# A change to a kernel

A Trainium2 kernel in raw Bass. Each change is traced through the code before it is run; then its result is given, and at the end why.

## The inputs

From the reference program:

~~~python
D_MODEL = 1024
BATCH = 1
SEQ = 128
DEPTH = 1
DEC_BATCH = 1
DEC_SEQ = 256
PAST_LEN = 128
GRID_W = 64
POOL_WIDTH = 512
POOL_GROUPS = 4
POOL_GROUP_DIM = POOL_WIDTH // POOL_GROUPS
POOL_WINDOWS = (2, 4, 8, 16)
MLSTM_HEADS = 4
MLSTM_HEAD_DIM = 128
MLSTM_WIDTH = MLSTM_HEADS * MLSTM_HEAD_DIM
MIX_WIDTH = POOL_WIDTH + MLSTM_WIDTH
N_DIR = 2
GATE_COLS = N_DIR * 2 * MLSTM_HEADS
IN_COLS = POOL_WIDTH + 4 * MLSTM_WIDTH + GATE_COLS
CHUNK = 64
N_EXPERTS = 64
TOP_K = 6
N_EXPERT_GROUPS = 8
TOPK_GROUPS = 4
EXPERT_DIM = 256
SHARED_DIM = 256
ROUTED_SCALE = 2.5
N_MOD = 6
EPS = 1e-6
kernel_name = "hybrid_pool_mlstm_moe_flow_step"
_drawn_inputs = setup_inputs
def setup_inputs(seed: int = 0) -> dict:
    key = jax.random.key(seed)
    ks = jax.random.split(key, 26)
    D = D_MODEL
    H, Dh = MLSTM_HEADS, MLSTM_HEAD_DIM
    def nrm(k, shape, s):
        return jax.random.normal(k, shape, jnp.float32) * s
    def gain(k):
        return 1.0 + nrm(k, (DEPTH, D), 0.05)
    b_i = nrm(ks[0], (DEPTH, N_DIR, 1, H), 0.1)
    b_f = 3.0 + 3.0 * jax.random.uniform(ks[1], (DEPTH, N_DIR, 1, H), jnp.float32)
    return {
        "x_prompt": nrm(ks[2], (BATCH, SEQ, D), 1.0),
        "x_sample": nrm(ks[3], (DEC_BATCH, DEC_SEQ, D), 1.0),
        "state_C": nrm(ks[4], (DEC_BATCH, DEPTH, N_DIR, H, Dh, Dh), 0.3),
        "state_n": nrm(ks[5], (DEC_BATCH, DEPTH, N_DIR, H, Dh), 0.3),
        "state_m": nrm(ks[6], (DEC_BATCH, DEPTH, N_DIR, H), 1.0),
        "c": nrm(ks[7], (DEC_BATCH, D), 1.0),
        "c_ctx": nrm(ks[8], (D,), 1.0),
        "w_ada": nrm(ks[9], (DEPTH, D, N_MOD * D), 0.5 * D ** -0.5),
        "b_ada": nrm(ks[10], (DEPTH, N_MOD * D), 0.1),
        "g_pre_mix": gain(ks[11]),
        "w_in": nrm(ks[12], (DEPTH, D, IN_COLS), D ** -0.5),
        "b_gate": jnp.concatenate([b_i, b_f], axis=2),
        "w_pool": nrm(ks[13], (DEPTH, POOL_GROUPS, POOL_GROUP_DIM, POOL_GROUP_DIM), POOL_GROUP_DIM ** -0.5),
        "pool_scale": 1.0 + nrm(ks[14], (DEPTH, POOL_WIDTH), 0.1),
        "w_out": nrm(ks[15], (DEPTH, MIX_WIDTH, D), MIX_WIDTH ** -0.5),
        "g_post_mix": gain(ks[16]),
        "g_pre_ffn": gain(ks[17]),
        "w_router": nrm(ks[18], (DEPTH, D, N_EXPERTS), D ** -0.5),
        "b_router": nrm(ks[19], (DEPTH, N_EXPERTS), 0.01),
        "w_expert_gu": nrm(ks[20], (DEPTH, N_EXPERTS, D, 2 * EXPERT_DIM), D ** -0.5),
        "w_expert_down": nrm(ks[21], (DEPTH, N_EXPERTS, EXPERT_DIM, D), EXPERT_DIM ** -0.5),
        "w_shared_gu": nrm(ks[22], (DEPTH, D, 2 * SHARED_DIM), D ** -0.5),
        "w_shared_down": nrm(ks[23], (DEPTH, SHARED_DIM, D), SHARED_DIM ** -0.5),
        "g_post_ffn": gain(ks[24]),
    }
def setup_inputs(seed=0):
    import zlib
    import numpy as np
    out = dict(_drawn_inputs(seed))
    spreads = {}
    factors = {'g_post_ffn': 4.048}
    for name, (base, spread) in spreads.items():
        noise = np.random.default_rng([zlib.crc32(name.encode()), seed]).standard_normal(out[name].shape)
        drawn = base * np.exp(spread * noise) if base else spread * noise
        out[name] = __import__('jax').numpy.asarray(drawn.astype(out[name].dtype))
    for name, factor in factors.items():
        out[name] = (out[name] * factor).astype(out[name].dtype)
    return out
~~~

## The kernel

This version passes the check below. Parts that the changes do not touch are left out, as marked.

~~~python
from contextlib import ExitStack
import numpy as np
import concourse.bass as bass
from concourse import mybir
P = 128
D = 1024
NC = D // P
T_CTX, T_LAT = 128, 256
T = T_CTX + T_LAT
NT = T // P
GRID_W = 64
WINDOWS = (2, 4, 8, 16)
H = 4
DH = 128
DV = DH + 1
MW = H * DH
# ... lines 17 to 32 left out
FIXED = 5
TRIPLES = 3
# ... lines 35 to 47 left out
def plan():
    three = list(range(FIXED, FIXED + TRIPLES))
# ... lines 50 to 68 left out
    for g in groups:
        first, made = 0, []
# ... lines 71 to 77 left out
PLAN = plan()
# ... lines 79 to 119 left out
AX = mybir.AxisListType
C_IDENT = 0
# ... lines 122 to 160 left out
    def add(self, instruction):
        instruction.then_inc(self.semaphore, 1)
        self.count = self.count + 1
    def wait(self):
        self.engine.wait_ge(self.semaphore, self.count)
    def link(self, instruction):
        self.add(instruction)
        self.wait()
def build_layer(nc, t_in, t_out):
    with ExitStack() as ctx:
        cursor = [(nc.sbuf_base + 31) // 32 * 32]
        def at(name, shape, offset, dt=F32):
            return nc.alloc_sbuf_tensor_at(name, shape, dt, offset=offset)
# ... lines 174 to 183 left out
        def sem(name):
            return ctx.enter_context(nc.semaphore(name))
# ... lines 186 to 202 left out
        tT_lo = at("tT_lo", [P, NC, T], cursor[0], F32R)
        hT_at = cursor[0]
        hT = place("hT", [P, NC, T])
        w_hi = [at(f"w_hi{k}", [P, NC // 2, MW], tail[k], F32R) for k in range(2)]
        tT_hi = [at(f"tT_hi{k}", [P, NC // 2, T], tail[2 + k], F32R) for k in range(2)]
# ... lines 208 to 217 left out
        part = at("part", [P, NE], cursor[0] + 2560)
# ... lines 219 to 231 left out
        BC = region(24576)
        Z = region(49152)
        w_gu.append(at("w_gu4", [P, NC, 2 * F], Z + 24576))
        w_dn.append(at("w_dn4", [P, 2, D], Z + 40960))
        assert cursor[0] <= nc.sbuf_usable_end, (cursor[0], nc.sbuf_usable_end)
        ident = const[:, C_IDENT:C_IDENT + P]
# ... lines 238 to 246 left out
        g_t = at("g_t", [36, T], BC + 3072)
# ... lines 248 to 251 left out
        ident_r = at("ident_r", [36, 36], BC + 23552, F32R)
        mx_hi = at("mx_hi", [36, T], BC + 3072, F32R)
# ... lines 254 to 262 stand in the diff
        w_pool = at("w_pool", [P, len(WINDOWS), P], BC + 21248)
        g_nat = at("g_nat", [36, 3, T], BC + 15104)
# ... lines 265 to 272 left out
        onehot_over = at("onehot_over", [P, NT, P], Z + 40960, F32R)
        last_sq = at("last_sq", [P, D], BC)
        last_t = [at("last_t0", [P, D], BC + 4096), at("last_t1", [P, D], Z + 24576), at("last_t2", [P, D], Z + 36864)]
        u_tok = at("u_tok", [P, NT, MW], Z)
        hsum = at("hsum", [P, NT, MW], Z)
        o_tok = at("o_tok", [P, NT, MW], Z + 6144)
        qT = at("qT", [P, H, T], Z + 12288)
        kT = at("kT", [P, H, T], Z + 18432)
        v1 = at("v1", [P, NT, H, DV], Z + 24576)
        k_tok = at("k_tok", [P, MW], Z + 30784)
        poolm = at("poolm", [P, len(WINDOWS), T_CTX + 2 * T_LAT], Z + 32832)
        c0n = at("c0n", [P, 2 * H, DV], Z + 43072)
        gT = at("gT", [P, 3, NT, 2 * H], Z + 47200)
        emT = at("emT", [P, NT, 2 * H], Z + 47488)
        modT = at("modT", [P, 2, NC, 2], Z + 47584)
# ... lines 288 to 294 stand in the diff
        h_lo = at("h_lo", [P, NT, NC, P], Z + 12288, F32R)
        gate_rows = [at("gate_ctx", [P, D], Z + 28672), at("gate_lat", [P, D], Z + 32768)]
        junk = at("junk", [P, D], Z + 36864)
        tn = at("tn", [P, D], Z + 24576)
        hp = at("hp", [P, D], Z + 28672)
# ... lines 300 to 329 left out
        def bank(b, a=0, z=512):
            return psum[:, 512 * b + a:512 * b + z]
        x_in, ct_in, const_in = sem("x_in"), sem("ct_in"), sem("const_in")
        rows_in, gate_in, pool_in = sem("rows_in"), sem("gate_in"), sem("pool_in")
# ... lines 334 to 341 left out
        dve_own, act_own = sem("dve_own"), sem("act_own")
        q_in, sel_ready, ada_part, ada_summed = sem("q_in"), sem("sel_ready"), sem("ada_part"), sem("ada_summed")
# ... lines 344 to 351 stand in the diff
            sem("gT_done"), sem("gT_ready"), sem("em_ready"), sem("ktok_done"), sem("ktok_ready"))
        w_lo_last = sem("w_lo_last")
# ... lines 354 to 391 left out
        def rows_to_dram(engine, m, first, end, semaphore):
            engine.dma_start(mod_dram[m, first:end, :].rearrange("i (j x) -> j i x", j=4), modrow[m:m + 97:32, first:end, :])\
                .then_inc(semaphore, 16)
        def row_from_dram(engine, dst, m, first, semaphore):
            engine.dma_start(dst, mod_dram[m:m + 1, first:first + 2, :].rearrange("m i x -> m (i x)").broadcast_to([P, D]))\
                .then_inc(semaphore, 16)
        w_ada = t_in["w_ada"][0].rearrange("(p c) n -> p c n", c=NC)
        w_in = t_in["w_in"][0].rearrange("(c p) n -> p c n", p=P)
# ... lines 400 to 404 left out
        COL = {"u": 0, "q": MW, "k": 2 * MW, "v": 3 * MW, "o": 4 * MW}
        order = ["a0", "a2", "q", "a1", "a3", "a4", "a5", "k", "v", "a6", "a7", "o", "u", "a8", "a9",
                 "w0", "w1", "a10", "a11", "s"]
        chunk = {name: i for i, name in enumerate(order)}
        PRE = len(order) // PSLOTS
        assert len(order) % PSLOTS == 0 and chunk["s"] % PSLOTS == PSLOTS - 1
# ... lines 411 to 432 left out
        def wait_chunk(engine, name):
            engine.wait_ge(gu_used[chunk[name] % PSLOTS], chunk[name] // PSLOTS + 1)
        def wait_unit(engine, n):
            if n in ends:
                wait_chunk(engine, ends[n])
            else:
                engine.wait_ge(z_done, n + 1 - sum(m < n for m in ends))
# ... lines 440 to 447 left out
        ON_ACT = (3, 7)
# ... lines 449 to 464 left out
        def last_low(engine, first, end, semaphore):
            s = chunk["w1"] % PSLOTS
            engine.wait_ge(w_hi_ready, LAST_HALF + 1)
            engine.tensor_tensor(w_lo[s][:, first:end, :], w_gu[s][:, first:end, :],
                                 w_hi[1][:, first - 4:end - 4, :].bitcast(F32), ALU.subtract).then_inc(semaphore, 1)
        def three(t, out, lhs, rhs, start, stop):
            t.matmul(out, lhs[0], rhs[0], start=start, stop=False)
            t.matmul(out, lhs[0], rhs[1], start=False, stop=False)
            return t.matmul(out, lhs[1], rhs[0], start=False, stop=stop)
# ... lines 474 to 478 left out
        def natural(d, tile):
            if d == 0:
                return slice(P * tile, P * tile + P)
            first = T_CTX - 1 if tile == 0 else T - 1 - P * (tile - 1)
            last = first - P
# ... lines 484 to 509 left out
        HALF = (slice(0, NC // 2), slice(NC // 2, NC))
# ... lines 511 to 515 left out
        def gu_half(s, h):
            return gu_first[s] if h is HALF[0] else gu_in[s]
# ... lines 518 to 535 left out
        def columns_of(b, c):
            first = unit[b][c, 0]
            steps = [unit[b][c, g] - first for g in (1, 2)]
            assert all(unit[b][c, g] == first + sum(d for n, d in enumerate(steps) if g >> n & 1)
# ... lines 540 to 542 left out
            at_bit = [slice(None) if 1 << (4 - n) in steps else first >> (4 - n) & 1 for n in range(5)]
# ... lines 544 to 549 left out
        def _(sp):
# ... lines 551 to 553 left out
            def constants_of_mixer():
# ... lines 555 to 557 left out
                with nc.allow_non_contiguous_dma(reason="a few hundred single values"):
                    sp.dma_start(pool_scale, t_in["pool_scale"][0].rearrange("(g e) -> e g", e=P)).then_inc(pool_in, 16)
                    sp.dma_start(c0n[:, :, DH:DV].rearrange("p r o -> p (r o)"),
# ... lines 561 to 567 stand in the diff
                if i >= PSLOTS:
                    sp.wait_ge(gu_used[s], i // PSLOTS)
                if name == "q" and "q" in issued[turn + 1:]:
# ... lines 571 to 576 left out
                if name == "a6":
# ... lines 578 to 681 left out
            for n in range(2):
                cols = slice(512 * n, 512 * (n + 1))
# ... lines 684 to 688 left out
        def _(a):
            own = Chain(a, act_own)
            a.wait_ge(zeroed, 1)
# ... lines 692 to 694 left out
            a.dma_start(const[:, :], t_in["shape_constants"]).then_inc(const_in, 16)
            own.link(a.activation(sum_sq2[:, 0:1], eps, ACT.Sqrt))
            a.wait_ge(x_in, 16 * NT)
            for i in range(NT):
                own.link(a.activation(hT[:, 0:4, 0:D // 4], x[:, i, :].rearrange("p (a b) -> p a b", a=4), ACT.Square,
                                      accum_out=sum_sq[:, i:i + 1]))
            a.activation(sum_sq, sum_sq, ACT.Sqrt, bias=eps, scale=1.0 / D).then_inc(sq_ready, 1)
            a.wait_ge(ct_in, 32)
            a.activation(scT[:, :, 0:2], ct.rearrange("p m c -> p c m"), ACT.Silu).then_inc(sc_ready, 1)
            def high(k):
                w, half = SPLIT[k]
                i = chunk[w]
                if k == 0:
                    a.wait_ge(q_in, 16)
                else:
                    a.wait_ge(gu_in[i % PSLOTS], 16 * (i // PSLOTS + 1))
                half_free(a, k)
                a.activation(w_hi[half][:, :, :], w_gu[i % PSLOTS][:, 4 * half:4 * half + 4, :], ACT.Copy)\
                    .then_inc(w_hi_ready, 1)
            high(0)
            def shifted(c):
                for m, (lo, hi) in enumerate(((0, T_CTX), (T_CTX, T))):
                    a.activation(hT[:, c, lo:hi], psum[:, T * c + lo:T * c + hi], ACT.Identity,
                                 bias=modT[:, 0, c, m:m + 1], scale=modT[:, 1, c, m:m + 1]).then_inc(h1_act, 1)
            def high_tokens(first, end):
                here = [c for c in range(end) if c in ON_ACT]
                a.wait_ge(h1_dve, 2 * (end - len(here)))
                if here:
                    a.wait_ge(h1_act, 2 * len(here))
                a.activation(tT_hi[first // 4][:, first % 4:end - 4 * (first // 4), :], hT[:, first:end, :], ACT.Copy)\
                    .then_inc(th_ready, 1)
            a.wait_ge(modT_ready, 1)
# ... lines 727 to 729 left out
            high(1)
            a.wait_ge(modT_ready, 2)
# ... lines 732 to 737 stand in the diff
                if w == "q":
                    a.activation(qT[:, i, :], bank(z_bank(n), 0, T), ACT.Copy).then_inc(z_act, 1)
                elif w == "k":
                    a.activation(kT[:, i, :], bank(z_bank(n), 0, T), ACT.Copy, scale=DH ** -0.5).then_inc(z_act, 1)
                elif w == "u":
                    a.activation(u_tok[:, i, :], bank(z_bank(n)), ACT.Copy).then_inc(z_act, 1)
# ... lines 744 to 759 stand in the diff
            for d in range(2):
                a.dma_start(t_out[4][0, 0, d].rearrange("(h o) -> h o", o=1),
                            g_b[32 * d:32 * d + H, T_CTX - 1:T_CTX]).then_inc(m_out, 16)
            a.wait_ge(mod_a_ready, 2)
# ... lines 764 to 769 stand in the diff
            a.activation(emT[:, :, :], gT[:, 1, :, :], ACT.Exp, scale=-1.0).then_inc(em_ready, 1)
            for rows, dst, src in MAXIMA:
                a.activation(mx_hi[rows, dst], g_lf[rows, src], ACT.Copy).then_inc(mxhi_ready, 1)
            high(8)
            for n in range(11, 14):
                z_evac(n)
            own.link(a.activation(sum_sq2[:, 0:1], eps, ACT.Exp))
            high(9)
# ... lines 778 to 784 stand in the diff
            def high_pool():
                a.wait_ge(yp_ready, 3)
                a.activation(tT_hi[0][:, :, :], hT[:, 0:4, :], ACT.Copy).then_inc(th_ready, 1)
            def numerators(n):
# ... lines 789 to 793 left out
                for i in range(1, NT):
                    a.activation(nd[n % 2][:, i, :], bank(7, DV * (i - 1), DV * i), ACT.Copy,
                                 scale=gT[:, 2, i, row:row + 1]).then_inc(nd_ready, 1)
                a.activation(c0n[:, row, :], bank(7, 2 * DV, 3 * DV), ACT.Copy).then_inc(c_ready, 1)
            def exponentials(n):
# ... lines 799 to 802 left out
                a.activation(kw[n % 2][:, :], k_tok[:, DH * h:DH * (h + 1)], ACT.Copy,
                             scale=gT[:, 2, 0, row:row + 1]).then_inc(kw_ready, 1)
                a.wait_ge(masked, n + 1)
                if n >= 2:
                    a.wait_ge(p_ready, n - 1)
                for b, (ks, qs) in enumerate(blocks(d)):
# ... lines 809 to 815 stand in the diff
            a.activation(hT[:, 0, :], bank(6, 0, T), ACT.Copy, scale=pool_scale[:, 0:1]).then_inc(yp_first, 1)
            exponentials(1)
# ... lines 818 to 823 left out
            for i in range(NT):
                a.wait_ge(mT_done, i + 1)
                a.activation(tT_hi[1][:, :, P * i:P * i + P], bank(6 + i % 2).rearrange("p (h t) -> p h t", h=H), ACT.Copy)\
                    .then_inc(mhi_ready, 1)
            def norm_mix(i):
# ... lines 829 to 833 left out
                a.activation(sum_sq[:, i:i + 1], sum_sq[:, i:i + 1], ACT.Sqrt, bias=eps, scale=1.0 / D)\
                    .then_inc(msq, 1)
            def norm_x1(i):
                a.wait_ge(x1_ready, i + 1)
                own.link(a.activation(junk[:, :], x[:, i, :], ACT.Square, accum_out=sum_sq2[:, i:i + 1]))
                a.activation(sum_sq2[:, i:i + 1], sum_sq2[:, i:i + 1], ACT.Sqrt, bias=eps, scale=1.0 / D)\
                    .then_inc(xsq, 1)
            def high_part(i):
                a.wait_ge(hp_ready, i + 1)
                a.activation(h_hi[:, i, :, :], hp[:, :].rearrange("p (q c) -> p c q", c=NC), ACT.Copy).then_inc(hi_ready, 1)
            def h2T_evac(i):
                for half in range(2):
                    a.wait_ge(h2T_done, 2 * i + half + 1)
                    a.activation(hT[:, 4 * half:4 * half + 4, P * i:P * i + P],
                                 bank(2 * i + half).rearrange("p (c t) -> p c t", c=4), ACT.Copy).then_inc(h2T_ready, 1)
# ... lines 849 to 856 left out
            high(12)
            high(13)
# ... lines 859 to 883 left out
            def f_first(i):
                for n in range(2):
                    a.wait_ge(f_done, 2 * i + n + 1)
                    a.activation(f_acc[:, i, 512 * n:512 * (n + 1)], bank(5 + n), ACT.Copy).then_inc(f_added, 1)
# ... lines 888 to 893 left out
            def hgT_evac(b, c):
# ... lines 895 to 902 left out
                a.activation(dst, src, ACT.Copy).then_inc(hgT_ready, 1)
# ... lines 904 to 907 left out
            def y_high(s_last, loads, source=Y):
                a.wait_ge(dn_used[s_last], loads + dn_base(s_last))
                a.activation(y_hi[:, :], bank(source, 0, 1024), ACT.Copy).then_inc(yhi_ready, 1)
            def y_high_halves(s_last, loads, source=Y):
                a.wait_ge(first_half_done, 1)
                a.activation(y_hi[:, 0:512], bank(source), ACT.Copy).then_inc(yhi_ready, 1)
                a.wait_ge(dn_used[s_last], loads + dn_base(s_last))
                a.activation(y_hi[:, 512:1024], bank(source + 1), ACT.Copy).then_inc(yhi_ready, 1)
# ... lines 916 to 942 left out
            def over(jj, q):
                p = jj * 2 + (GROUPS + q)
                loads = jj + (loads_of(2 * q + 1) + 1)
                for n in range(2):
                    a.wait_ge(hgT_done, p * 2 + (NC * NB - 2 * GROUPS + n + 1))
                    a.activation(hgT_over[:, 4 * n:4 * n + 4, :], bank(n).rearrange("p (c s) -> p c s", c=4), ACT.Copy)\
# ... lines 949 to 952 left out
            def squares(i, tile):
                own.link(a.activation(last_sq[:, :], tile, ACT.Square, accum_out=sum_sq[:, i:i + 1]))
                a.activation(sum_sq[:, i:i + 1], sum_sq[:, i:i + 1], ACT.Sqrt, bias=eps, scale=1.0 / D)\
# ... lines 956 to 959 left out
            with a.If(n_pairs < 1):
                a.wait_ge(f_added, FIRST_ADDED)
                for c in range(5):
                    a.activation(f_hi[:, c, :], f_acc[:, c // 2, 512 * (c % 2):512 * (c % 2 + 1)], ACT.Copy)\
# ... lines 964 to 990 left out
        def _(v):
# ... lines 992 to 995 left out
            v.memset(eps, EPS).then_inc(zeroed, 1)
            own.add(v.memset(modrow[:, :, :], 0.0))
            v.memset(grow[:, :, :, :], 0.0).then_inc(zeroed, 1)
# ... lines 999 to 1021 stand in the diff
                return v.scalar_tensor_tensor(modrow[:, i:i + 2, :], modrow[:, i:i + 2, :], 1.0, grow[:, g, :, :],
                                              ALU.add, ALU.mult)
            def modulation(half):
                ada_evac(half)
                ada_evac(2 + half)
                v.wait_ge(mod_ready, 2 * half + 2)
# ... lines 1028 to 1030 left out
                v.tensor_copy(modT[:, :, 4 * half:4 * half + 4, :],
                              bank(6, P, P + 32).rearrange("p (a c m) -> p a c m", a=2, c=NC)[:, :, 4 * half:4 * half + 4, :])\
                    .then_inc(modT_ready, 1)
                v.wait_ge(modT_ready, half + 1)
            def shifted(c):
                if c + 1 in ON_ACT:
                    v.wait_ge(h1_act, 2 * ON_ACT.index(c + 1) + 2)
                for m, (lo, hi) in enumerate(((0, T_CTX), (T_CTX, T))):
                    v.tensor_scalar(hT[:, c, lo:hi], psum[:, T * c + lo:T * c + hi], modT[:, 1, c, m:m + 1],
                                    modT[:, 0, c, m:m + 1], ALU.mult, ALU.add).then_inc(h1_dve, 1)
# ... lines 1041 to 1046 stand in the diff
            for half in range(2):
                modulation(half)
                for c in range(4 * half, 4 * half + 3):
# ... lines 1050 to 1052 left out
            def ada_sums(i, c_first=0, c_end=NC):
                n = chunk[f"a{i}"]
                s = n % PSLOTS
                done = 15 * sorted(ada_acc).index(i)
                if c_first == 0:
# ... lines 1058 to 1076 stand in the diff
                            continue
                        v.wait_ge(ada_part, done + 2 * (c - 1) + m + 1)
                        if (c, m) == (NC - 1, 1):
                            v.wait_ge(ada_part, done + 15)
# ... lines 1081 to 1095 stand in the diff
                    ins = v.tensor_scalar(dst[32:36, P * tile:P * tile + P],
                                          bank(6, 0, T)[64 * b + 32:64 * b + 36, natural(1, tile)],
                                          b_gate[32:36, b:b + 1], None, ALU.add)
                    own.add(ins)
            own.wait()
            v.scalar_tensor_tensor(g_t[:, :], g_lf[:, :], -1.0, g_lf[:, :], ALU.mult, ALU.max).then_inc(abs_ready, 1)
            own.link(v.tensor_scalar(g_lf[:, :], g_lf[:, :], 0.0, None, ALU.min))
            v.wait_ge(soft_ready, 1)
            own.link(v.tensor_tensor(g_lf[:, :], g_lf[:, :], g_t[:, :], ALU.subtract))
# ... lines 1105 to 1108 left out
            own.link(v.tensor_tensor(g_u[:, :], g_in[:, :], g_b[:, :], ALU.subtract))
            for (lo, hi), init in zip(SEG, (0.0, m0)):
                own.add(v.tensor_tensor_scan(g_mx[:, lo:hi], g_u[:, lo:hi], g_u[:, lo:hi], init, ALU.max, ALU.max))
            own.wait()
# ... lines 1113 to 1127 stand in the diff
                    .then_inc(z_dve, 1)
            ada_sums(6, 5)
            v.wait_ge(gT_done, 1)
            v.tensor_copy(gT[:, :, :, :].rearrange("p a i r -> p (a i r)"), bank(1, T, T + 72)).then_inc(gT_ready, 1)
            ada_evac(5)
            ada_sums(7)
            ada_sums(8, 0, 6)
            ada_evac(6)
            ada_evac(7)
            ada_sums(8, 6)
            ada_sums(9)
            ada_evac(8)
# ... lines 1140 to 1145 left out
            def pool_out(g):
                v.wait_ge(yp_done, g + 1)
                v.tensor_scalar(hT[:, g, :], bank(6 + g % 2, 0, T), pool_scale[:, g:g + 1], None, ALU.mult)\
                    .then_inc(yp_ready, 1)
            def modulations():
                v.wait_ge(mod_ready, 10)
# ... lines 1152 to 1222 left out
            for i in range(NT):
                v.wait_ge(mhi_ready, i + 1)
                v.tensor_tensor(tT_lo[:, 4:8, P * i:P * i + P], bank(6 + i % 2).rearrange("p (h t) -> p h t", h=H),
                                tT_hi[1][:, :, P * i:P * i + P].bitcast(F32), ALU.subtract).then_inc(mT_ready, 1)
# ... lines 1227 to 1277 left out
            v.wait_ge(mod_ready, 12)
# ... lines 1279 to 1360 left out
            def first_onehot(j, columns, last=False):
                for column in columns:
                    r, first, n = PLAN[j][column]
# ... lines 1364 to 1422 left out
            v.tensor_scalar(diag_s[:, :], ident[0:NE, 0:NE], items[0:NE, 1:2], None, ALU.mult).then_inc(order_item_ready, 1)
# ... lines 1424 to 1447 left out
            def over_items():
# ... lines 1449 to 1465 left out
                v.tensor_scalar(diag_r[:, :], ident[:, 0:N_OVER + 2], items[:, 1:2], None, ALU.mult).then_inc(item_ready, 1)
# ... lines 1467 to 1473 left out
            def low_y(p, source=Y):
                v.wait_ge(yhi_ready, p + 1)
                v.tensor_tensor(y_lo[:, :], bank(source, 0, 1024), y_hi[:, :].bitcast(F32), ALU.subtract).then_inc(y_ready, 1)
            def low_y_halves(source):
                for n in range(2):
                    cols = slice(512 * n, 512 * (n + 1))
                    v.wait_ge(yhi_ready, GROUPS + n)
                    v.tensor_tensor(y_lo[:, cols], bank(source + n), y_hi[:, cols].bitcast(F32), ALU.subtract).then_inc(y_ready, 1)
# ... lines 1482 to 1564 left out
            def result(i, made):
# ... lines 1566 to 1568 left out
                for cols in [slice(0, D)] if i < NT - 1 else [slice(0, 512), slice(512, D)]:
# ... lines 1570 to 1588 left out
            with v.If(n_pairs < 1):
                own.link(v.tensor_copy(ident_f[:, :], ident))
                for c in range(5):
                    cols = slice(512 * (c % 2), 512 * (c % 2 + 1))
                    v.wait_ge(fhi_ready, c + 1)
                    v.tensor_tensor(f_lo[:, c // 2, cols], f_acc[:, c // 2, cols], f_hi[:, c, :].bitcast(F32), ALU.subtract)\
# ... lines 1595 to 1599 left out
            with v.Else():
# ... lines 1601 to 1617 left out
                closing([first for first, _ in CLOSING])
        @block.gpsimd
        def _(g):
            g.wait_ge(zeroed, 2)
            ada_rows = t_in["b_ada"][0].rearrange("(i j x) -> j i x", i=12, j=4)
            for m in range(2):
                g.dma_start(modrow[m:m + 97:32, :, :], ada_rows).then_inc(rows_in, 16)
                for n, name in enumerate(("g_pre_mix", "g_post_mix", "g_pre_ffn")):
                    g.dma_start(grow[m:m + 97:32, n, :, :], t_in[name][0].rearrange("(i j x) -> j i x", i=2, j=4))\
# ... lines 1627 to 1633 stand in the diff
                        .then_inc(gate_in, 16)
                    g.dma_start(m0[32 * d:32 * d + H, :], t_in["state_m"][0, 0, d].rearrange("(h o) -> h o", o=1))\
                        .then_inc(gate_in, 16)
# ... lines 1637 to 1641 left out
            for n, (rows, dst, src) in enumerate(MAXIMA):
                g.tensor_tensor(mx_lo[rows, dst], g_lf[rows, src], mx_hi[rows, dst].bitcast(F32), ALU.subtract)\
# ... lines 1644 to 1648 left out
            g.tensor_tensor(tT_lo[:, 0:4, :], hT[:, 0:4, :], tT_hi[0][:, :, :].bitcast(F32), ALU.subtract).then_inc(tl_ready, 1)
# ... lines 1650 to 1654 left out
            for m in range(2):
                for k, first in enumerate((4, 8, 6)):
                    row_from_dram(g, bc[:, 3 * m + k, :], m, first, bc_in[m])
# ... lines 1658 to 1672 left out
        def _(t):
            def ada(i):
                n = chunk[f"a{i}"]
                s = n % PSLOTS
# ... lines 1677 to 1683 stand in the diff
                for c in range(NC):
                    for j in range(4):
                        ins = t.matmul(bank(b, P * (i % 4), P * (i % 4) + P)[32 * j:32 * j + 32, :],
                                       scT[:, c, :], w_gu[s][:, c, P * j:P * j + P],
                                       start=(c == 0), stop=(c == NC - 1), tile_position=(0, 32 * j))
                ins.then_inc(gu_used[s], 1)
# ... lines 1690 to 1696 stand in the diff
                for m in range(2):
                    for j in range(4):
                        ins = t.matmul(ada_out(i)[32 * j:32 * j + 32, :],
                                       sel[:, m, :], ada_acc[i][:, m, P * j:P * j + P],
                                       start=(m == 0), stop=(m == 1), tile_position=(0, 32 * j))
                ins.then_inc(ada_summed, 1)
            t.wait_ge(const_in, 16)
            for i in range(NT):
                t.wait_ge(xn_ready, i + 1)
                for c in range(NC):
                    ins = t.transpose(psum[:, T * c + P * i:T * c + P * i + P], xn[:, i, P * c:P * c + P], ident)
            ada(0)
            ada(2)
# ... lines 1710 to 1713 left out
            def modulation_T(half):
                t.wait_ge(mod_a_ready, half + 1)
                if half:
                    t.wait_ge(modT_ready, half)
                for i in (half, 2 + half):
                    ins = t.matmul(bank(6, P + 8 * i, P + 8 * i + 8), modrow[:, i, :],
                                   ident.rearrange("p (j r) -> p j r", j=4)[:, :, 0:2], start=True, stop=True)
                ins.then_inc(modT_done, 1)
            modulation_T(0)
            keep_warm(3)
            WI_TI, WI_TL, WL_TI = range(3)
            def q_part(h, half, product, js):
                s = chunk["q"] % PSLOTS
                cols = slice(DH * h, DH * (h + 1))
                for j in js:
                    c = 4 * half + j
                    w = w_lo[s][:, c, cols] if product == WL_TI else w_hi[half][:, j, cols]
                    x_part = tT_lo[:, c, :] if product == WI_TL else tT_hi[half][:, j, :]
# ... lines 1732 to 1734 left out
            def q_high(heads, half):
                t.wait_ge(w_hi_ready, half + 1)
                for n, js in enumerate(((0, 1), (2, 3))):
# ... lines 1738 to 1743 stand in the diff
                        q_part(h, half, WI_TL, js)
            def q_low(heads, half):
                t.wait_ge(w_lo_ready, half + 1)
                for h in heads:
                    ins = q_part(h, half, WL_TI, range(4))
# ... lines 1749 to 1765 stand in the diff
                s = chunk[w] % PSLOTS
                for half in range(2):
                    t.wait_ge(w_lo_ready, SPLIT.index((w, half)) + 1)
                    for n in units:
                        i = z_units[n][1]
                        prior = before(n)
                        if half == 0 and prior is not None:
                            if prior in by_act:
                                t.wait_ge(z_act, by_act.index(prior) + 1)
                            else:
                                t.wait_ge(z_dve, by_dve.index(prior) + 1)
                        for j in range(4):
                            c = 4 * half + j
                            if w == "k":
                                cols = slice(DH * i, DH * (i + 1))
                                ins = three(t, bank(z_bank(n), 0, T), (w_hi[half][:, j, cols], w_lo[s][:, c, cols]),
                                            (tT_hi[half][:, j, :], tT_lo[:, c, :]), c == 0, c == NC - 1)
                            else:
                                cols = slice(P * i, P * (i + 1))
                                ins = three(t, bank(z_bank(n)), (tT_hi[half][:, j, cols], tT_lo[:, c, cols]),
                                            (w_hi[half][:, j, :], w_lo[s][:, c, :]), c == 0, c == NC - 1)
                        if half:
# ... lines 1788 to 1793 stand in the diff
                for h in range(H):
# ... lines 1795 to 1814 stand in the diff
                    keys_T()
# ... lines 1816 to 1831 stand in the diff
            t.wait_ge(mod_ready, 8)
            def differences(g):
                if g >= 2:
                    t.wait_ge(dT_ready, g - 1)
                cols = slice(P * g, P * g + P)
# ... lines 1837 to 1842 left out
            def pooled(g):
                t.wait_ge(dT_ready, g + 1)
                if g == 0:
                    t.wait_ge(mod_ready, 10)
# ... lines 1847 to 1859 left out
            def minus_maxima(n):
# ... lines 1861 to 1863 left out
                q = slice(32 * d, 32 * d + H)
# ... lines 1865 to 1867 left out
            ada_total(9)
# ... lines 1869 to 1959 left out
            EVERY = [(i, part) for i in range(NT) for part in (h_hi, h_lo)]
            def gather(b, c, products=range(2 * NT)):
# ... lines 1962 to 1964 left out
                for n in products:
                    i, part = EVERY[n]
# ... lines 1967 to 1988 left out
            t.wait_ge(mod_ready, 12)
# ... lines 1990 to 2289 left out
def kernel(**inputs):
# ... lines 2291 to 2298 left out
    for key, a in arrays.items():
        t_in[key[3:]] = nc.dram_tensor(key, a.shape, mybir.dt.from_np(a.dtype), kind="ExternalInput").ap()
# ... lines 2301 to 2304 left out
~~~

## The check

Each version is built for the chip and then run in the instruction-level simulator with its race detector on. The run must end, and the outputs must be finite and agree with the reference within bounds. A version can fail by a data race, a semaphore race, a deadlock, NaN or inf, wrong values, a read of memory that it has not written, or a refusal by the build. The simulator fills memory that was never written with NaN and refuses most reads of bytes that still belong to an earlier tile. The race detector takes semaphore waits and drains, with what follows from them, as order. Queue order serves between TensorE's matmuls and transposes, except in the row-tile case below; on another engine it does not order a compute instruction's write after an earlier compute instruction's read, whatever the distance. It also counts as data races, when nothing orders them, two engines on one PSUM bank and 32-partition quadrant, reads included; two matmuls from different row tiles of one tiling mode into one bank and quadrant; and two Pool instructions in which different Q7 cores both read or both write the same 16 partitions, the cores being counted from each operand's start partition. A wait on an engine's compute instruction covers its earlier compute instructions. Most reads of SBUF or PSUM bytes last written under another tensor's name are refused, padding included.

## Change 1, to the kernel above

~~~diff
--- before.py
+++ after.py
@@ -254,9 +254,10 @@
         mx_lo = at("mx_lo", [36, T], BC + 4608, F32R)
         nd = [at("nd0", [P, NT, DV], BC + 6144), at("nd1", [P, NT, DV], BC + 7712)]
         kw = [at("kw0", [P, DH], BC + 10816), at("kw1", [P, DH], BC + 11328)]
-        wg_hi = at("wg_hi", [P, NC, P], BC + 12288, F32R)
-        wg_lo = at("wg_lo", [P, NC, P], BC + 16384, F32R)
-        wgs = at("wgs", [P, NC, 16], BC + 20480)
+        gate_part = at("gate_part", [P, T], BC + 12288)
+        gate_sum = at("gate_sum", [P, P], BC + 13824)
+        gate_row = at("gate_row", [P, 32], BC + 14336)
+        wgs = at("wgs", [P, NC, 32], BC + 16384)
         e_t = [at("e0", [P, 4, P], BC + 15104), at("e1", [P, 4, P], BC + 17152)]
         p_t = [at("p0", [P, 4, P], BC + 19200), at("p1", [P, 4, P], BC + 21248)]
         dT = [at("dT0", [P, T], BC + 6144), at("dT1", [P, T], BC + 7712)]
@@ -288,7 +289,7 @@
         def ada_out(i):
             return bank(5 if i in (5, 7) else 6 if i == 9 else 1, 0, P)
         sel = at("sel", [P, 2, 32], BC + 23296)
-        ada_acc = {4: at("ada_acc4", [P, 2, 512], Z), 5: at("ada_acc5", [P, 2, 512], Z + 4096),
+        ada_acc = {5: at("ada_acc5", [P, 2, 512], Z + 4096),
                    6: at("ada_acc6", [P, 2, 512], BC + 10240), 7: at("ada_acc7", [P, 2, 512], Z),
                    8: at("ada_acc8", [P, 2, 512], BC + 6144), 9: at("ada_acc9", [P, 2, 512], BC + 10240)}
         h_hi = at("h_hi", [P, NT, NC, P], Z, F32R)
@@ -344,8 +345,8 @@
         zeroed, sc_ready, sq_ready, xn_ready = sem("zeroed"), sem("sc_ready"), sem("sq_ready"), sem("xn_ready")
         mod_ready, modT_done, modT_ready = sem("mod_ready"), sem("modT_done"), sem("modT_ready")
         mod_a_ready, h1_act, h1_dve = sem("mod_a_ready"), sem("h1_act"), sem("h1_dve")
-        wgp_ready, gates_done, z_done, z_act, z_dve = (
-            sem("wgp_ready"), sem("gates_done"), sem("z_done"), sem("z_act"), sem("z_dve"))
+        gates_done, z_done, z_act, z_dve = sem("gates_done"), sem("z_done"), sem("z_act"), sem("z_dve")
+        gate_part_ready = sem("gate_part_ready")
         abs_ready, soft_ready, scans_ready, w_ready, nat_ready = (
             sem("abs_ready"), sem("soft_ready"), sem("scans_ready"), sem("w_ready"), sem("nat_ready"))
         gT_done, gT_ready, em_ready, ktok_done, ktok_ready = (
@@ -561,7 +562,7 @@
                                 t_in["state_n"][0, 0].rearrange("d h k -> k (d h)")).then_inc(state_in, 16)
                 sp.dma_start(w_router[:, :, :], t_in["w_router"][0].rearrange("(p c) n -> p c n", c=NC)).then_inc(router_in, 16)
                 sp.dma_start(b_router[:, :], t_in["b_router"][0:1, :].broadcast_to([P, NE])).then_inc(router_in, 16)
-            issued = ["a0", "a2", "q", "a1", "a3", "q", "a4", "k", "v", "a5", "a6", "o", "a7"] + order[chunk["u"]:]
+            issued = ["a0", "a2", "q", "a1", "a3", "q", "k", "a4", "v", "a5", "a6", "o", "a7"] + order[chunk["u"]:]
             for turn, name in enumerate(issued):
                 i = chunk[name]
                 s = i % PSLOTS
@@ -732,6 +733,8 @@
             shifted(7)
             high_tokens(*PARTS[2])
             high_tokens(*PARTS[3])
+            a.wait_ge(gates_done, 2)
+            a.activation(gate_part[:, :], bank(3, 0, T), ACT.Copy).then_inc(gate_part_ready, 1)
             def z_evac(n):
                 w, i = z_units[n]
                 wait_unit(a, n)
@@ -744,16 +747,12 @@
                 else:
                     a.activation(o_tok[:, i, :], bank(z_bank(n)), ACT.Sigmoid).then_inc(z_act, 1)
             high(2)
+            a.wait_ge(abs_ready, 1)
+            own.link(a.activation(g_t[:, :], g_t[:, :], ACT.Exp, scale=-1.0))
+            a.activation(g_t[:, :], g_t[:, :], ACT.Ln, bias=1.0).then_inc(soft_ready, 1)
             for n in range(4):
                 z_evac(n)
             high(3)
-            a.wait_ge(abs_ready, 1)
-            own.link(a.activation(g_t[:, :], g_t[:, :], ACT.Exp, scale=-1.0))
-            a.activation(g_t[:, :], g_t[:, :], ACT.Ln, bias=1.0).then_inc(soft_ready, 1)
-            high(4)
-            for n in range(4, 8):
-                z_evac(n)
-            high(5)
             a.wait_ge(scans_ready, 1)
             a.activation(g_t[:, 0:T_CTX], g_u[:, 0:T_CTX], ACT.Exp, bias=g_lf[:, T_CTX - 1:T_CTX]).then_inc(w_ready, 1)
             a.activation(g_t[:, T_CTX:T], g_lf[:, T_CTX:T], ACT.Exp, bias=m0).then_inc(w_ready, 1)
@@ -764,6 +763,10 @@
             for m in range(2):
                 a.dma_start(grow[m:m + 97:32, 0, :, :], t_in["g_post_ffn"][0].rearrange("(i j x) -> j i x", i=2, j=4))\
                     .then_inc(grow2_in, 16)
+            high(4)
+            for n in range(4, 8):
+                z_evac(n)
+            high(5)
             high(6)
             high(7)
             a.wait_ge(gT_ready, 1)
@@ -778,7 +781,7 @@
             a.wait_ge(ktok_done, 1)
             a.activation(k_tok[:, :], bank(0), ACT.Copy).then_inc(ktok_ready, 1)
             high(10)
-            a.wait_ge(ada_summed, 4)
+            a.wait_ge(ada_summed, 3)
             for n in range(14, 17):
                 z_evac(n)
             high(11)
@@ -809,7 +812,7 @@
                     src = em[d][:, qs, :] if ks == qs else bank(4 + d, P * qs, P * qs + P)
                     ins = a.activation(e_t[n % 2][:, b, :], src, ACT.Exp, bias=gT[:, 0, ks, row:row + 1])
                 ins.then_inc(e_ready, 1)
-            a.wait_ge(ada_summed, 6)
+            a.wait_ge(ada_summed, 5)
             a.wait_ge(pool_in, 48)
             exponentials(0)
             a.wait_ge(yp_done, 1)
@@ -999,23 +1002,28 @@
             own.link(v.memset(sel[:, :, :], 0.0))
             for m in range(2):
                 v.memset(sel[:, m, m:m + 1], 1.0).then_inc(sel_ready, 1)
-            own.add(v.memset(wg_hi[:, :, :].bitcast(F32), 0.0))
-            own.add(v.memset(wg_lo[:, :, :].bitcast(F32), 0.0))
+            v.memset(wgs[:, :, :], 0.0).then_inc(zeroed, 1)
+            own.add(v.memset(gate_sum[:, :], 0.0))
             own.add(v.memset(v1[:, :, :, DH:DV], 1.0))
             own.wait()
             v.wait_ge(sq_ready, 1)
             own.link(v.reciprocal(rstd, sum_sq))
             for i in range(NT):
                 v.tensor_scalar(xn[:, i, :], x[:, i, :], rstd[:, i:i + 1], None, ALU.mult).then_inc(xn_ready, 1)
+            v.wait_ge(const_in, 16)
+            own.link(v.tensor_reduce(gate_row[:, :], ident.rearrange("p (j r) -> p r j", j=4), AX.X, ALU.add))
+            for d in range(2):
+                v.tensor_copy(gate_sum[:, :].rearrange("p (g d r) -> p g d r", g=2, d=2)[:, :, d, 0:H],
+                              gate_row[:, 8 * d:8 * d + 8].rearrange("p (g h) -> p g h", g=2)).then_inc(sel_ready, 1)
             def ada_evac(i):
                 if i == 0:
                     v.wait_ge(rows_in, 16 * 8)
                 if i in ada_acc:
-                    v.wait_ge(ada_summed, i - 3)
+                    v.wait_ge(ada_summed, i - 4)
                     v.tensor_tensor(modrow[:, i, :], ada_out(i), modrow[:, i, :], ALU.add)                        .then_inc(mod_ready, 1)
                     return
                 wait_chunk(v, f"a{max(i, 2 + i % 2)}")
-                b = 6 + i % 2
+                b = 0 if i == 4 else 6 + i % 2
                 v.tensor_tensor(modrow[:, i, :], bank(b, P * (i % 4), P * (i % 4) + P), modrow[:, i, :], ALU.add)\
                     .then_inc(mod_ready, 1)
             def one_plus(i, g):
@@ -1041,6 +1049,8 @@
             def low_tokens(n):
                 first, end = PARTS[n]
                 v.wait_ge(th_ready, n + 1)
+                if first >= 4:
+                    v.wait_ge(gates_done, 1)
                 v.tensor_tensor(tT_lo[:, first:end, :], hT[:, first:end, :],
                                 tT_hi[first // 4][:, first % 4:end - 4 * (first // 4), :].bitcast(F32), ALU.subtract)\
                     .then_inc(tl_ready, 1)
@@ -1058,19 +1068,13 @@
                     v.wait_ge(gu_in[s], 16 * (n // PSLOTS + 1))
                     if i >= 6:
                         wait_chunk(v, f"a{i - 1}")
-                    if i == 4:
-                        v.wait_ge(h1_act, 2 * len(ON_ACT))
-                    elif i == 5:
+                    if i == 5:
                         v.wait_ge(z_act, 4)
-                    elif i == 6:
-                        v.wait_ge(gates_done, 1)
-                    elif i == 7:
-                        v.wait_ge(ada_summed, 1)
                     elif i == 9:
-                        v.wait_ge(ada_summed, 3)
+                        v.wait_ge(ada_summed, 2)
                 for c in range(c_first, c_end):
                     for m in range(2):
-                        part = bank((4 if i == 4 else 6) + m)
+                        part = bank(6 + m)
                         out, w, k = part if c < NC - 1 else ada_acc[i][:, m, :], w_gu[s][:, c, :], scT[:, c, m:m + 1]
                         if c == 0:
                             v.tensor_scalar(out, w, k, None, ALU.mult).then_inc(ada_part, 1)
@@ -1081,15 +1085,7 @@
                         ins = v.scalar_tensor_tensor(out, w, k, part, ALU.mult, ALU.add)
                         ins.then_inc(*((gu_used[s], 1) if (c, m) == (NC - 1, 1) else (ada_part, 1)))
             v.wait_ge(gate_in, 16 * 5)
-            for d in range(2):
-                for g in range(2):
-                    here = slice(64 * g + 32 * d, 64 * g + 32 * d + H)
-                    there = slice(8 * d + 4 * g, 8 * d + 4 * g + H)
-                    own.link(v.tensor_copy(wg_hi[:, :, here], wgs[:, :, there]))
-                    v.tensor_tensor(wg_lo[:, :, here], wgs[:, :, there], wg_hi[:, :, here].bitcast(F32), ALU.subtract)\
-                        .then_inc(wgp_ready, 1)
-            ada_sums(4)
-            v.wait_ge(gates_done, 1)
+            v.wait_ge(gates_done, 3)
             for b, dst in enumerate((g_in, g_lf)):
                 own.add(v.tensor_scalar(dst[0:32, :], bank(6, 0, T)[64 * b:64 * b + 32, :], b_gate[0:32, b:b + 1], None, ALU.add))
                 for tile in range(NT):
@@ -1113,15 +1109,15 @@
             own.add(v.tensor_scalar(g_lf[:, :], g_mx[:, :], -1.0, None, ALU.mult))
             own.wait()
             v.tensor_tensor(g_b[:, :], g_b[:, :], g_mx[:, :], ALU.add).then_inc(scans_ready, 1)
-            ada_sums(5)
+            ada_evac(4)
             v.wait_ge(scans_ready, 1)
             v.wait_ge(w_ready, 2)
             for n, rows in enumerate((g_u, g_b, g_t)):
                 v.tensor_copy(g_nat[0:32, n, :], rows[0:32, :]).then_inc(nat_ready, 1)
                 v.tensor_copy(g_nat[32:36, n, 0:T_CTX], rows[32:36, natural(1, 0)]).then_inc(nat_ready, 1)
                 v.tensor_copy(g_nat[32:36, n, T_CTX:T], rows[32:36, T - 1:T_CTX - 1:-1]).then_inc(nat_ready, 1)
+            ada_sums(5)
             ada_sums(6, 0, 5)
-            ada_evac(4)
             for n in range(8, 11):
                 wait_unit(v, n)
                 v.tensor_copy(v1[:, z_units[n][1], :, 0:DH], bank(z_bank(n)).rearrange("p (h e) -> p h e", h=H))\
@@ -1627,7 +1623,8 @@
                         .then_inc(rows_in, 16)
             low(g, 0)
             g.wait_ge(gu_in[3], 16)
-            g.dma_start(wgs[:, :, :], w_in[:, :, 5 * MW:5 * MW + 16]).then_inc(gate_in, 16)
+            g.wait_ge(zeroed, 3)
+            g.dma_start(wgs[:, :, 0:16], w_in[:, :, 5 * MW:5 * MW + 16]).then_inc(gate_in, 16)
             with nc.allow_non_contiguous_dma(reason="a few single gate and state values"):
                 for d in range(2):
                     g.dma_start(b_gate[32 * d:32 * d + H, :], t_in["b_gate"][0, d].rearrange("g h -> h g"))\
@@ -1677,7 +1674,7 @@
                 if i == 0:
                     t.wait_ge(sc_ready, 1)
                 t.wait_ge(gu_in[s], 16 * (n // PSLOTS + 1))
-                b = 6 + i % 2
+                b = 0 if i == 4 else 6 + i % 2
                 if i >= 4:
                     t.wait_ge(mod_ready, max(i - 1, 4))
                     t.wait_ge(z_act, min(i - 1, 4))
@@ -1690,7 +1687,7 @@
             def ada_total(i):
                 wait_chunk(t, f"a{i}")
                 t.wait_ge(sel_ready, 2)
-                t.wait_ge(mod_ready, i if i == 4 else min(i - 1, 7))
+                t.wait_ge(mod_ready, min(i - 1, 7))
                 t.wait_ge(z_act, 8)
                 if i >= 6:
                     t.wait_ge(gT_ready, 1)
@@ -1738,6 +1735,7 @@
                     t.wait_ge(th_ready, 2 * half + 2 if half == 0 else 2 * half + n + 1)
                     for h in heads:
                         q_part(h, half, WI_TI, js)
+            def q_high_low(heads, half):
                 for n, js in enumerate(((0, 1), (2, 3))):
                     t.wait_ge(tl_ready, 2 * half + n + 1)
                     for h in heads:
@@ -1749,17 +1747,42 @@
                     if half:
                         ins.then_inc(gu_used[chunk["q"] % PSLOTS] if h == H - 1 else z_done, 1)
                 return ins
+            def gate_parts(last, operands):
+                for c, token_part in operands:
+                    j = c % 4
+                    ins = t.matmul(bank(3, 0, T)[32 * j:32 * j + 32, :], wgs[:, c, :], token_part,
+                                   start=(c >= 4), stop=(last and token_part is operands[-4 + j][1]), tile_position=(0, 32 * j))
+                ins.then_inc(gates_done, 1)
+            def gates_second():
+                t.wait_ge(gate_in, 16 * 5)
+                t.wait_ge(h1_dve, 2 * (NC - len(ON_ACT)))
+                t.wait_ge(h1_act, 2 * len(ON_ACT))
+                gate_parts(False, [(c, hT[:, c, :]) for c in range(4, NC)])
+            def gates_first():
+                gate_parts(True, [(c, tT_hi[0][:, c, :].bitcast(F32)) for c in range(4)]
+                           + [(c, tT_lo[:, c, :].bitcast(F32)) for c in range(4)])
+            def gates():
+                t.wait_ge(gate_part_ready, 1)
+                t.wait_ge(sel_ready, 4)
+                t.wait_ge(modT_ready, 2)
+                t.matmul(bank(6, 0, T), gate_sum[:, :], gate_part[:, :], start=True, stop=True).then_inc(gates_done, 1)
             def q_chunk():
                 q_high((0, 1, 2), 0)
                 ada(1)
+                q_high_low((0, 1, 2), 0)
+                ada(3)
                 q_low((0, 1), 0)
-                ada(3)
+                modulation_T(1)
                 q_low((2,), 0)
-                modulation_T(1)
                 t.wait_ge(mod_ready, 4)
                 q_high((3,), 0)
+                q_high_low((3,), 0)
                 q_low((3,), 0).then_inc(half_used, 1)
+                gates_second()
+                gates_first()
                 q_high(range(H), 1)
+                gates()
+                q_high_low(range(H), 1)
                 q_low(range(H), 1)
             def z_chunk(w):
                 units = [n for n, (name, _) in enumerate(z_units) if name == w]
@@ -1788,6 +1811,18 @@
                             ins.then_inc(gu_used[s] if n in ends else z_done, 1)
                     if half == 0:
                         ins.then_inc(half_used, 1)
+                        if w == "v":
+                            gates_T()
+            def gates_T():
+                t.wait_ge(w_ready, 2)
+                t.wait_ge(nat_ready, 9)
+                for a_ in range(3):
+                    for tile in range(NT):
+                        col = T + 24 * a_ + 8 * tile
+                        ins = t.matmul(bank(1, col, col + 2 * H), g_nat[:, a_, P * tile:P * tile + P],
+                                       ident[0:36, 0:64].rearrange("p (d r) -> p d r", d=2)[:, :, 0:H],
+                                       start=True, stop=True)
+                ins.then_inc(gT_done, 1)
             def keys_T():
                 t.wait_ge(z_act, 8)
                 t.wait_ge(abs_ready, 1)
@@ -1795,20 +1830,12 @@
                     ins = t.transpose(bank(0, DH * h, DH * (h + 1)), kT[:, h, 0:P], ident)
                 ins.then_inc(ktok_done, 1)
             for w in "qkvou":
-                if w == "k":
-                    wait_chunk(t, "a4")
                 if w == "q":
                     q_chunk()
                 else:
                     z_chunk(w)
                 if w == "q":
-                    t.wait_ge(wgp_ready, 4)
-                    for c in range(NC):
-                        ins = three(t, bank(6, 0, T), (wg_hi[:, c, :], wg_lo[:, c, :]),
-                                    (tT_hi[c // 4][:, c % 4, :], tT_lo[:, c, :]), c == 0, c == NC - 1)
-                    ins.then_inc(gates_done, 1)
-                if w == "k":
-                    ada_total(4)
+                    ada(4)
                 if w == "o":
                     ada_total(6)
                     ada_total(7)
@@ -1816,16 +1843,6 @@
                 if w == "u":
                     ada_total(8)
                 if w == "v":
-                    t.wait_ge(mod_ready, 5)
-                    t.wait_ge(w_ready, 2)
-                    t.wait_ge(nat_ready, 9)
-                    for a_ in range(3):
-                        for tile in range(NT):
-                            col = T + 24 * a_ + 8 * tile
-                            ins = t.matmul(bank(1, col, col + 2 * H), g_nat[:, a_, P * tile:P * tile + P],
-                                           ident[0:36, 0:64].rearrange("p (d r) -> p d r", d=2)[:, :, 0:H],
-                                           start=True, stop=True)
-                    ins.then_inc(gT_done, 1)
                     ada_total(5)
             t.wait_ge(pool_in, 48)
             t.wait_ge(z_act, 14)
~~~

### Trace

1. The diff, hunk by hunk.
 - SBUF: `wg_hi`/`wg_lo` go. `gate_part`, `gate_sum` and `gate_row` come, and `wgs` becomes [P, 8, 32] at BC+16384.
 - `ada_acc` loses key 4.
 - Semaphore `wgp_ready` goes and `gate_part_ready` comes.
 - SP issues k before a4.
 - ACT: copy of bank 3 to `gate_part`. The softplus pair moves before `z_evac(0..3)`. The scan exponentials move before `high(4)`. `ada_summed` waits become 3 and 5.
 - DVE: memsets of `wgs` and `gate_sum`, a reduce and copies for `gate_sum`, and `ada_evac` offset i - 4 with bank 0 for i == 4. `low_tokens` waits on `gates_done`. `ada_sums(4)` goes, several waits go, and `ada_sums(5)` moves.
 - Pool: waits `zeroed` 3, then DMAs 16 of 32 columns.
 - PE: `ada(4)` in bank 0, `q_high` split, new `gate_parts`, `gates_second`, `gates_first` and `gates`. `gates_T` moves between the halves of v. `ada_total(4)` goes.

2. Bytes from BC. `gate_part` is 12288–13824, `gate_sum` 13824–14336, `gate_row` 14336–14464, `wgs` 16384–17408. `g_nat` is 15104–19712 and overlaps `wgs`. `ada_acc[6]` is 10240–14336 and overlaps `gate_part` and `gate_sum`. Both overlaps are written by DVE only after `v.wait_ge(gates_done, 3)`, whose increment is on the matmul that reads `gate_sum` and `gate_part`, behind all `wgs` reads on PE. The ACT write of `gate_part` precedes it through `gate_part_ready`. Closed.

3. Is the reduction matrix right? `gate_row[p, r]` sums `ident[p, 32j + r]` over j, giving 1 where p % 32 == r. Column 64g+32d+h of `gate_sum` takes `gate_row[:, 8d+4g+h]`, the old `there`. The product therefore adds partitions 32j+8d+4g+h over four j and lands on the old `here` row. The memset is waited by `own.wait()`, the reduce by `own.link`, and `const_in` is waited. `sel_ready` counts 2 memsets plus 2 copies = 4, all from DVE.

4. `wgs` columns 16–31: DVE zeroes them with `zeroed` = 3, and Pool waits 3 before the DMA. PE waits `gate_in` 80 before reading, and only columns 0–15 come from DRAM. All 32 columns are written under the name `wgs`. Each DMA run is 16 contiguous floats.

5. `gate_parts`: c = 4 writes partitions 0–31 of bank 3 with start, and c = 7 writes 96–127 with start. Then c = 0..3 high and c = 0..3 low add without start. The zero region is the bank times the written quadrant (the Trainium skill, PSUM), so the four starts do not clear each other. In `gates_first`, `token_part is operands[-4 + j][1]` is true only for the low operand of c = j. All tiles are in one row tile. Sum: w·hT for the upper half, w·(hi+lo) for the lower half, all chunks once. Operands are fp32 views, both K = 128, N = 384.

6. `hT` and `tT_lo` share the address. Could `low_tokens(2)` overwrite `hT[:, 4:]` before `gates_second` reads it? `if first >= 4: v.wait_ge(gates_done, 1)` closes that. Is it a deadlock? `gates_second` needs `h1_dve` 12 and `h1_act` 4. DVE's loop covers c = 0,1,2 and 4,5,6, that is 12 increments. Where exactly the `low_tokens` calls stand is left out (1050–1052). ACT's `shifted(7)` stands before `high_tokens(*PARTS[2])` and needs nothing from those with `first >= 4`. `gate_in` comes from Pool after `gu_in[3]` and `zeroed`. No printed cycle.

7. For `gates_first`, `q_high((3,),0)` waited `th_ready` 2 and `q_high_low` waited `tl_ready` 2. Both halves of the lower tokens are in place.

8. Is bank 3 in use by q head 3? PE waits `mod_ready` 4 for head 3, which concerns banks 6 and 7, and the old gate matmul took bank 6 right after q with no evacuation wait. `ada_sums(5)`, using banks 6 and 7, waits `z_act` 4, exactly head 3. Head 3 is thus in bank 7 by these lines, though `z_bank` itself is left out. The earlier contents of bank 3 (chunks 4 and 5 of the transposes) have been read once the h1 counts are full. ACT's read ends before `gate_part_ready`, which PE waits in `gates()` before any k unit.

9. Bank 6 in `gates()`: DVE's read of `modT` is covered by `modT_ready` 2, and ada 0 and 2 by `mod_ready` 4. DVE waits for gate reads by `own.wait()` before `ada_sums` writes bank 6.

10. q reordering: `ada(3)` now follows `q_high_low((0,1,2),0)`, whose `tl_ready` waits stood before `ada(1)` earlier, so DVE must already deliver them before `modulation(1)`. `modulation_T(1)` needs ada 1 and 3, both issued.

11. `ada(4)`: chunk 5. The slot count is 4 or 5 by the assert; with 4 it is slot 1, `gu_in[1]` ≥ 32, and the load needs `gu_used[1]` ≥ 1 from a2. It waits `mod_ready` 4 and `z_act` 3, so bank 0 (if head 0) is evacuated. ACT reaches `z_evac(0)` after `abs_ready`, which DVE gives after `gates_done` 3, already issued on PE. ACT's `high(2)` needs `half_used` 1 and chunk k, whose slot 3 was freed by a1. No cycle. `ada_evac(4)` waits chunk a4 and reads bank 0, columns 0–127.

12. Who writes bank 0 next? `keys_T` comes behind `ada_total(6)`, whose `mod_ready` 5 covers `ada_evac(4)`. v and o cannot be in banks 1 or 5, since the old gate transposes and totals used these directly afterwards without a wait for their evacuation. `keys_T` likewise excludes o from bank 0. k must use 4 or 5, from the old a4 wait. Banks 2–5 for k and 2–4 for v and o fit every line. The table is left out, so k in bank 0 or 1 is not excluded by print, but nothing printed shows it.

13. `gates_T` in bank 1 while v accumulations are open: v is not in bank 1, so its starts clear nothing there. All four q evacuations, `z_evac(0..3)`, precede `w_ready` on ACT, and ACT waits through `scans_ready`. `nat_ready` 9 comes from DVE before `ada_sums(5)`, so DVE does not wait for v there.

14. Counts: totals run 5, 6, 7, 8, 9 = `ada_summed` 1..5. `ada_evac(5)` waits 1. ACT before u waits 3 (5, 6, 7), later 5. `ada_sums(9)` waits 2, which is total 6, owner of the same bytes. `ada_sums(7)` at Z had waited for accumulator 4, now gone. `ada_part` bases follow `sorted(ada_acc)`: 5→0, 6→15. `mod_ready` still rises in order 5, 6, 7.

15. ACT's earlier scan wait: DVE's scan path needs `soft_ready`, issued before it, and no k evacuation. `high(4)` then waits k half 0 on PE, which needs q evacuations already done. SP: a6 needs a4 used, a7 needs a5 used. Both are reached.

16. No fault found. The riskiest access is `ada(4)` in bank 0 beside the k units, closed before `keys_T` by `t.wait_ge(mod_ready, min(i - 1, 7))`, with the bank table unseen. The in-place `hT` read is closed by the `gates_done` 1 wait. The forecast is a pass.

Verdict before the run: it passes the check (chance of passing: 79 in 100).

### Result

The version passed the check.

## Why change 1 passed

A near version read memory that it had not written, or went out of bounds:

~~~text
RuntimeError: Attempt to read data for sbuf tensor hT_73 (id: 30) accessed memory that's potentially conflicting with
  - tT_lo_72 (line 173, 
~~~

From that version to this one (the hunks that bear on the fault; 4 others are left out):

~~~diff
--- before.py
+++ after.py
@@ -1050,4 +1050,6 @@
                 first, end = PARTS[n]
                 v.wait_ge(th_ready, n + 1)
+                if first >= 4:
+                    v.wait_ge(gates_done, 1)
                 v.tensor_tensor(tT_lo[:, first:end, :], hT[:, first:end, :],
                                 tT_hi[first // 4][:, first % 4:end - 4 * (first // 4), :].bitcast(F32), ALU.subtract)\
@@ -1748,13 +1748,18 @@
                         ins.then_inc(gu_used[chunk["q"] % PSLOTS] if h == H - 1 else z_done, 1)
                 return ins
-            def gate_parts():
+            def gate_parts(last, operands):
+                for c, token_part in operands:
+                    j = c % 4
+                    ins = t.matmul(bank(3, 0, T)[32 * j:32 * j + 32, :], wgs[:, c, :], token_part,
+                                   start=(c >= 4), stop=(last and token_part is operands[-4 + j][1]), tile_position=(0, 32 * j))
+                ins.then_inc(gates_done, 1)
+            def gates_second():
                 t.wait_ge(gate_in, 16 * 5)
                 t.wait_ge(h1_dve, 2 * (NC - len(ON_ACT)))
                 t.wait_ge(h1_act, 2 * len(ON_ACT))
-                for c in range(NC):
-                    j = c % 4
-                    ins = t.matmul(bank(3, 0, T)[32 * j:32 * j + 32, :], wgs[:, c, :], hT[:, c, :],
-                                   start=(c < 4), stop=(c >= 4), tile_position=(0, 32 * j))
-                ins.then_inc(gate_part_done, 1)
+                gate_parts(False, [(c, hT[:, c, :]) for c in range(4, NC)])
+            def gates_first():
+                gate_parts(True, [(c, tT_hi[0][:, c, :].bitcast(F32)) for c in range(4)]
+                           + [(c, tT_lo[:, c, :].bitcast(F32)) for c in range(4)])
             def gates():
                 t.wait_ge(gate_part_ready, 1)
@@ -1774,5 +1779,6 @@
                 q_high_low((3,), 0)
                 q_low((3,), 0).then_inc(half_used, 1)
-                gate_parts()
+                gates_second()
+                gates_first()
                 q_high(range(H), 1)
                 gates()
~~~

`hT` and `tT_lo` start at one address: `hT_at = cursor[0]` directly follows the `tT_lo` placement at `cursor[0]`. DVE's `low_tokens` turns values into residuals in place, so after it the bytes belong to `tT_lo`. That is where the gate sum could most easily break.

The near version read `hT[:, c, :]` for all eight chunks. By program order PE had already waited for `tl_ready` 2 in `q_high_low`, so chunks 0 to 3 held residuals under the other name. Its upper chunks had no wait against `low_tokens` either. The message names `hT_73` against `tT_lo_72` but no instruction; the first matmul, c = 0, is the likely reader.

The passing version reads `hT` only for c = 4..7, and `if first >= 4: v.wait_ge(gates_done, 1)` holds the upper overwrite until those reads finish. For c = 0..3 it reads `tT_hi[0]` and `tT_lo` under their own names and adds both products, which restores the value. Counts 2 and 3 of `gates_done` then release the ACT copy and the DVE gate reads. The deciding rule, that most reads of SBUF or PSUM bytes last written under another tensor's name are refused, is the check's. On a chip the near version's lower products would use residuals instead of values; not run.

The trace in hindsight. Step 6 decided it, with steps 5 and 7 covering the lower half: the `gates_done` 1 wait guards the upper `hT` reads, and the lower chunks are read as high plus low.

Step 11 is false in "The slot count is 4 or 5 by the assert": with 20 chunks and `s` at index 19, the assert also admits 1, 2, 10 and 20. `gu_in[3]` excludes 1 and 2 only. Step 15's "a6 needs a4 used" silently takes four slots.

Steps 8, 12 and 13 inferred the unprinted bank table, and step 6 left the place of the `low_tokens` calls open. The pass settles that none of these brings a failure in the simulator, not the exact table.

To carry over. When a new matmul reads a tensor that another engine converts in place under a second name, check for each chunk whether the read comes before the conversion, with a wait that holds the conversion back, or after it under the new name.
